# A change to a kernel

A Trainium2 kernel in raw Bass. Each change is traced through the code before it is run; then its result is given, and at the end why.

## The inputs

From the reference program:

~~~python
D_MODEL = 1024
BATCH = 1
SEQ = 128
DEPTH = 2
DEC_BATCH = 1
DEC_SEQ = 256
PAST_LEN = 128
GRID_W = 64
ROPE_BASE = 10000.0
EPS = 1e-6
Q_BLOCK = 128
MLA_HEADS = 8
MLA_NOPE = 64
MLA_ROPE = 32
MLA_V = 64
MLA_Q_RANK = 384
MLA_KV_RANK = 256
GQA_HEADS = 8
GQA_KV_HEADS = 2
GQA_DIM = 64
DIFF_HEADS = 4
DIFF_DIM = 64
DIFF_V = 2 * DIFF_DIM
N_EXPERTS = 16
EXPERT_FF = 1024
CAPACITY_FACTOR = 2
N_BRANCH = 3
IN_SIZES = (MLA_Q_RANK, MLA_KV_RANK, MLA_ROPE,
            GQA_HEADS * GQA_DIM, GQA_KV_HEADS * GQA_DIM, GQA_KV_HEADS * GQA_DIM,
            DIFF_HEADS * 2 * DIFF_DIM, DIFF_HEADS * 2 * DIFF_DIM, DIFF_HEADS * DIFF_V,
            D_MODEL, D_MODEL, D_MODEL)
IN_COLS = sum(IN_SIZES)
kernel_name = 'hybrid_diffusion_mla_gqa_diffattn_ec_step'
~~~

The reference program's inputs, by name, type and shape:

~~~text
x_prompt: float32 [1, 128, 1024]
x_sample: float32 [1, 256, 1024]
cache_mla_ckv: float32 [1, 2, 128, 256]
cache_mla_kpe: float32 [1, 2, 128, 32]
cache_gqa_k: float32 [1, 2, 128, 2, 64]
cache_gqa_v: float32 [1, 2, 128, 2, 64]
cache_diff_k: float32 [1, 2, 128, 4, 128]
cache_diff_v: float32 [1, 2, 128, 4, 128]
c: float32 [1, 1024]
c_ctx: float32 [1024]
w_ada: float32 [2, 1024, 6144]
b_ada: float32 [2, 6144]
norm1: float32 [2, 1024]
norm2: float32 [2, 1024]
w_in: float32 [2, 1024, 6048]
mla_q_norm: float32 [2, 384]
mla_kv_norm: float32 [2, 256]
mla_w_uq: float32 [2, 384, 768]
mla_w_uk: float32 [2, 256, 8, 64]
mla_w_uv: float32 [2, 256, 8, 64]
gqa_q_norm: float32 [2, 64]
gqa_k_norm: float32 [2, 64]
diff_lam_q1: float32 [2, 64]
diff_lam_k1: float32 [2, 64]
diff_lam_q2: float32 [2, 64]
diff_lam_k2: float32 [2, 64]
diff_subln: float32 [2, 128]
w_br_mla: float32 [2, 512, 1024]
w_br_gqa: float32 [2, 512, 1024]
w_br_diff: float32 [2, 512, 1024]
w_out: float32 [2, 1024, 1024]
w_router: float32 [2, 1024, 16]
w_gate: float32 [2, 16, 1024, 1024]
w_up: float32 [2, 16, 1024, 1024]
w_down: float32 [2, 16, 1024, 1024]
final_norm: float32 [1024]
~~~

## The kernel

This version passes the check below. Parts that the changes do not touch are left out, as marked.

~~~python
from contextlib import ExitStack
import math
import numpy as np
import concourse.bass as bass
from concourse import mybir
F32 = mybir.dt.float32
ALU = mybir.AluOpType
ACT = mybir.ActivationFunctionType
AX = mybir.AxisListType.X
P = 128
D = 1024
KC = D // P
DEPTH = 2
NT = 3
TOK = NT * P
# ... lines 16 to 19 left out
NE, FF = 16, 1024
CAP_S, CAP_P = 32, 16
CAP = CAP_S + CAP_P
XW = 64
ATT = 2976
SLOTS = 8
SLOT = 2048
# ... lines 27 to 30 left out
EXP_UNITS = 12
ALL_EXP = NE * EXP_UNITS
GE = 4
NG = NE // GE
BF = 512
ZA_W, ZG_W, ZD_W = 672, 768, 1536
# ... lines 37 to 41 left out
C_COS = C_ONE + P
# ... lines 43 to 50 left out
def constants(w):
# ... lines 52 to 56 left out
    at = C_COS
    tables = []
    for width in (64, 32):
        half = width // 4
        freqs = (np.float32(10000.0) ** (-np.arange(half, dtype=np.float32) / np.float32(half))).astype(np.float32)
# ... lines 62 to 72 left out
    for layer in range(DEPTH):
        c[:, C_LAM + 2 * layer] = lam_init(layer)
        c[:, C_LAM + 2 * layer + 1] = 1.0 - lam_init(layer)
        at = C_COLS + 64 * layer
        for name, n in (("norm1", KC), ("norm2", KC), ("b_ada", 6 * KC)):
            c[:, at:at + n] = np.asarray(w[name])[layer].reshape(n, P).transpose(1, 0)
# ... lines 79 to 81 left out
    c[:, C_COND:C_COND + KC] = np.asarray(w["c_ctx"]).reshape(KC, P).transpose(1, 0)
    c[:, C_COND + KC:C_W] = np.asarray(w["c"]).reshape(KC, P).transpose(1, 0)
# ... lines 84 to 87 left out
    def at(self, layer, n):
        return layer * self.per + (n + self.base)
# ... lines 90 to 95 left out
for _j, (_kind, _) in enumerate(JOBS):
    MAPS += [(_j, m) for m in range(1 if _kind == "mla" else 2)]
    OUTS += [(_j, m) for m in range(2 if _kind == "gqa" else 1)]
MAP_AT = {jm: n for n, jm in enumerate(MAPS)}
OUT_AT = {jm: n for n, jm in enumerate(OUTS)}
# ... lines 101 to 135 left out
USERS = [("c0", t, h) for t in range(NT) for h in range(2)]
# ... lines 137 to 148 left out
USER_AT = {u: n for n, u in enumerate(USERS)}
# ... lines 150 to 159 left out
def user_banks():
    fill_of = {u: (i, len(FILL[i]) - k) for i in range(NJ) for k, u in enumerate(FILL[i])}
    bank, before, latest, holder = [], [], {6: -2, 7: -1}, {}
    for n, user in enumerate(USERS):
# ... lines 164 to 168 left out
        bank.append(b)
        before.append(holder.get(b))
        latest[b], holder[b] = n, n
    return bank, before
# ... lines 173 to 183 left out
for _u in range(4):
    PLAN += [("ada", 0, 2 * _u), ("c0", _u), ("ada", 0, 2 * _u + 1)] if _u == 0 else \
        [("ada", 0, 2 * _u), ("ada", 0, 2 * _u + 1), ("c0", _u)]
# ... lines 187 to 194 left out
UNIT = {u: n for n, u in enumerate(PLAN)}
def placed(extra):
    place, order, uses, loads, last = {}, [], [0] * (SLOTS + extra), [0] * (SLOTS + extra), {}
    def put(layer, units, slots):
        loads[slots[0]] += 1
        for unit, slot in zip(units, slots):
            place[layer, unit] = slot, slots[0], loads[slots[0]], uses[slot] + 1
        order.append((layer, units, slots, [uses[slot] for slot in slots]))
        for slot in slots:
            uses[slot] += 1
            last[slot] = len(order)
    for layer in range(DEPTH):
# ... lines 207 to 209 left out
        whole = body.index(("ada", 1, KC - 1))
        turn = [n % SLOTS for n in range(whole)] + [4]
        turn += [(5, 0, 1, 2, 4, 3)[n % RING] for n in range(len(body) - len(turn))]
        for unit, n in zip(body, turn):
            put(layer, [unit], [ring[n]])
        at = [place[layer, u][0] for u in body[-RING:]]
# ... lines 216 to 222 stand in the diff
        else:
            turn = sooner + [11] + later + last_open
        for slot in (sooner + later if layer + 1 < DEPTH else turn) + turn:
            of, unit = ahead.pop(0) if ahead else (layer, experts.pop(0))
            put(of, [unit], [slot])
        once_more = turn if layer + 1 < DEPTH else []
# ... lines 229 to 231 left out
        for slot in once_more:
            put(layer, [experts.pop(0)], [slot])
        n = 0
        while experts:
            slots = turn[n % len(turn)]
            n += 1
            for part in [slots] if len(experts) > 12 else [[slot] for slot in slots[:len(experts)]]:
# ... lines 239 to 244 stand in the diff
        return 2 * ZA_W
    if kind in ("c1", "c2"):
        return 2 * 768
    if kind == "uq":
        return 768 * (2 if unit[1] == 0 else 1)
    return SLOT
def packed_attention(w):
    out = np.zeros((DEPTH, ATT_UNITS, P, SLOT), np.float32)
    w_ada = w["w_ada"].reshape(DEPTH, KC, P, 3, SLOT)
    w_in = w["w_in"].reshape(DEPTH, KC, P, -1).transpose(0, 2, 1, 3)
    w_uq = w["mla_w_uq"].reshape(DEPTH, QR // P, P, -1).transpose(0, 2, 1, 3)
    w_br = [w[f"w_br_{n}"].reshape(DEPTH, 4, P, D).transpose(0, 2, 1, 3) for n in ("mla", "gqa", "diff")]
    w_out = w["w_out"].reshape(DEPTH, KC, P, D).transpose(0, 2, 1, 3)
    for n, unit in enumerate(PLAN):
        kind, u = unit[0], unit[1]
        two = slice(2 * u, 2 * u + 2)
        if kind == "ada":
            part = w_ada[:, unit[2], :, u]
        elif kind in ("scale2", "gain2"):
            c = 1024 * (kind == "gain2")
            part = w_ada[:, two, :, 2, c:c + 1024].transpose(0, 2, 1, 3)
        elif kind == "c0":
            part = w_in[:, :, two, 0:ZA_W]
        elif kind == "c1":
            part = w_in[:, :, two, ZA_W:ZA_W + ZG_W]
        elif kind == "c2":
            c = ZA_W + ZG_W + 768 * (u // 4)
            part = w_in[:, :, 2 * (u % 4):2 * (u % 4) + 2, c:c + 768]
        elif kind == "uq":
            part = w_uq[:, :, two]
        elif kind.startswith("gate"):
            c = ATT + D * int(kind[4]) + 256 * u
            part = w_in[:, :, :, c:c + 256]
        elif kind.startswith("br"):
# ... lines 279 to 281 left out
        part = part.reshape(DEPTH, P, -1)
        out[:, n, :, 0:part.shape[2]] = part
    first = w["w_ada"][0].reshape(KC, P, 6, KC, P)[:, :, 0:2]
    for k in range(KC):
        out[0, UNIT["ada", 0, k]] = first[:, :, :, k].transpose(1, 0, 2, 3).reshape(P, SLOT)
    return out.reshape(DEPTH, ATT_UNITS * P, SLOT)
def packed_experts(w):
    parts = [w[n].reshape(DEPTH, NE, 4, 2, P, D).transpose(0, 1, 2, 4, 3, 5) for n in ("w_gate", "w_up", "w_down")]
    units = np.stack(parts, 2).reshape(DEPTH, ALL_EXP, P, SLOT)
    out = np.zeros((DEPTH, ALL_EXP, P * SLOT), np.float32)
    for layer, group, _, _ in placed(EXTRAS)[1]:
# ... lines 293 to 298 stand in the diff
def packed_vectors(w):
    out = np.zeros((DEPTH, P, VEC_W), np.float32)
    def put(at, x):
        out[:, :, at:at + x.shape[-1]] = x
        return at + x.shape[-1]
    at = 0
    for name in ("mla_q_norm", "mla_kv_norm", "gqa_q_norm", "gqa_k_norm", "diff_lam_q1", "diff_lam_q2", "diff_lam_k1",
                 "diff_lam_k2"):
        at = put(at, w[name][:, None, :])
    at = put(at, w["w_router"].reshape(DEPTH, KC, P, NE).transpose(0, 2, 1, 3).reshape(DEPTH, P, KC * NE))
    put(at, w["diff_subln"][:, :, None])
    at = VECS["cached"]
    for name in ("mla_ckv", "mla_kpe", "gqa_k", "gqa_v", "diff_k", "diff_v"):
        at = put(at, w["cache_" + name][0].reshape(DEPTH, P, -1))
    for name in ("mla_w_uk", "mla_w_uv"):
        at = put(at, w[name].reshape(DEPTH, 2, P, 512).transpose(0, 2, 1, 3).reshape(DEPTH, P, 1024))
    assert at == VECS["bias"]
    for j in range(4):
        for s in range(2):
            out[:, 32 * j + s, at:at + BF] = w["b_ada"][:, 2048 + BF * j:2048 + BF * j + BF]
            out[:, 32 * j + s, at + BF:at + BF + 256] = w["b_ada"][:, 5120 + 256 * j:5120 + 256 * j + 256]
# ... lines 320 to 324 left out
def backbone(nc, a):
    ctx = ExitStack()
    with ctx:
        arena = ctx.enter_context(nc.sbuf_tensor("arena", [P, 36800], F32))
        ring = ctx.enter_context(nc.sbuf_tensor("ring", [P, SLOTS, SLOT], F32))
        PS = ctx.enter_context(nc.psum_tensor("banks", [P, 8, BF], F32))
        def at(start, *shape):
            n = int(np.prod(shape))
            v = arena[:, start:start + n]
            names = "abcd"[:len(shape)]
            if len(shape) == 1:
                return v
            return v.rearrange(f"p ({' '.join(names)}) -> p {' '.join(names)}",
                               **{x: s for x, s in zip(names, shape)})
        hT = at(0, KC, TOK)
        XN = at(3072, NT, D)
        MG = at(3072, KC, TOK)
# ... lines 342 to 358 left out
        XN2 = at(9696, NT, D)
# ... lines 360 to 363 left out
        TMP = at(14816, 2, BF)
        SQG = at(3072, NT, 640)
        G1 = at(12768, 2, D)
# ... lines 367 to 373 left out
        YS = [at(5120, D), at(0, D)]
        AC = at(14816, BF)
        AT = at(15328, 4, P)
        DD = at(8192, NT, GE, CAP_S)
        DGT = [at(8576, TOK), at(8960, TOK)]
        AFT = at(8576, TOK)[0:NE]
        G2 = at(33760, BF)
        WK = at(8960, TOK)[0:NE]
        SN = at(14336, TOK)[0:NE]
        XG = at(12768, KC * GE * CAP + XW - CAP)
        AFF = at(9344, NT, NE)
# ... lines 385 to 390 stand in the diff
        X = at(28128, NT, D)
        GNQ = at(31200, QR)
        GNK = at(31584, KVR)
        GGQ = at(31840, 64)
        GGK = at(31904, 64)
        GNS, VEC, CTX, UKVS = at(31200, 768), at(34688 + C_W, 385), at(26080, 1568), at(15840, SLOT)
        ROW1 = at(31968, BF)
        ROW2 = at(32480, 256)
        ROW0 = at(33248, BF)
# ... lines 400 to 445 left out
        def columns(slot, q, h):
            c = TOK * q + HALF * h
            return slots[slot][:, 0:1536].rearrange("p (k n) -> p k n", k=2)[:, :, c:c + HALF]
# ... lines 449 to 452 left out
        def column_terms(units, f, q):
            b11, b12 = ([columns(units[u], q, h) for u in range(2)] for h in range(2))
            b21, b22 = ([columns(units[u], q, h) for u in range(2, 4)] for h in range(2))
# ... lines 456 to 458 left out
        def blocks(slot):
            w = slots[slot].rearrange("p (k n) -> p k n", k=KC)
            return w[:, 0:4, 0:P], w[:, 4:8, 0:P], w[:, 0:4, P:2 * P], w[:, 4:8, P:2 * P]
        def sem(name, per=0, base=0):
            return Signal(ctx.enter_context(nc.semaphore(name)), per, base)
        slots = [ring[:, i] for i in range(SLOTS)] + [at(c, SLOT) for c in EXTRA]
        assert len(EXTRA) == EXTRAS
        filled = [sem(f"filled{i}") for i in range(len(slots))]
        used = [sem(f"used{i}") for i in range(len(slots))]
        place, order = placed(EXTRAS)
        def span(group):
            if len(group) == 1:
                return slots[group[0]]
            if group[0] < SLOTS:
                return ring[:, group[0]:group[0] + 2].rearrange("p s n -> p (s n)")
            first, second = (EXTRA[i - SLOTS] for i in group)
            assert second == first + SLOT
            return at(first, 2 * SLOT)
        def held(g, e, c):
            first = c * GE * CAP + e * CAP
            return XG[:, first:first + XW]
# ... lines 480 to 505 left out
        sqd_ok, recd_ok, rootd_ok, ot2_ok = sem("sqd_ok", 4), sem("recd_ok", 1), sem("rootd_ok", 1), sem("ot2_ok", 1)
        sums_ok, gate_ok, tokens_ok = sem("sums_ok", 11), sem("gate_ok", 11), sem("tokens_ok", 3)
        tiles_ok, two_ok = sem("tiles_ok", 2), sem("two_ok", 6)
        rows_out, gain_out, g1_in, g2_in = sem("rows_out", 32), sem("gain_out", 64), sem("g1_in", 16), sem("g2_in", 64)
        x1_half, x1_ok, silu_ok = sem("x1_half", NT), sem("x1_ok", NT), sem("silu_ok", NE)
        shift_mm, shift_ok = sem("shift_mm", 2), sem("shift_ok", 2)
# ... lines 512 to 518 stand in the diff
        dgt_mm, dgt_ok = sem("dgt_mm", NG), sem("dgt_ok", NG)
        gu_mm = sem("gu_mm", 2 * NE)
        sig_ok, ac_ok, at_mm, at_ok = sem("sig_ok", NE), sem("ac_ok", NE, 1), sem("at_mm", NE, 1), sem("at_ok", NE)
        y_mm, y_ok = sem("y_mm", NE), sem("y_ok", NE, 1)
        comb_mm, comb_ok = sem("comb_mm", 6 * NG, 1), sem("comb_ok", 6 * NG, 1)
        dve_chain, pool_chain = sem("dve_chain", DVE_LINKS), sem("pool_chain", POOL_LINKS)
        yp_ok, gain_ok, prompt_ok = sem("yp_ok", 1), sem("gain_ok"), sem("prompt_ok")
# ... lines 526 to 529 left out
        def gather_prompt_bank(g, c):
            w = GE * CAP_P
# ... lines 532 to 542 left out
        def _(sp):
            sp.dma_start(CST[:, C_SEL:C_W], a["constants"][:, C_SEL:C_W]).then_inc(cond_in.s, 16)
            sp.dma_start(X[:, 0], a["x_prompt"].rearrange("b p d -> (b p) d")).then_inc(x_in[0].s, 16)
# ... lines 546 to 555 left out
            for of, units, group, taken in order:
                if units is None:
                    l, waiting = l + 1, dict(ready)
                    continue
                unit = units[0]
                if unit == ("c0", 0) and l == 0:
                    sp.dma_start(CST[:, 0:C_SEL], a["constants"][:, 0:C_SEL]).then_inc(const_in.s, 16)
                    for t in range(1, NT):
                        sp.dma_start(X[:, t], a["x_sample"].rearrange("b (t p) d -> t p (b d)", p=P)[t - 1])\
                            .then_inc(x_in[t].s, 16)
                for i, use in zip(group, taken):
                    if use:
                        sp.wait_ge(used[i].s, use)
                    if i in waiting and (unit[0] in ("expert", "gain2") or of > l):
                        apart(sp)
                        for signal, count in waiting.pop(i):
                            sp.wait_ge(signal.s, signal.at(l, count))
                i = group[0]
                if unit[0] == "expert":
# ... lines 575 to 580 stand in the diff
                    if unit in (("c0", 3), ("c1", 3)):
                        if l and unit[0] == "c0":
                            sp.wait_ge(comb_mm.s, comb_mm.at(l, 0))
                        for name, dst in (("norms", GNS), ("small", VEC), ("cached", CTX)) if unit[0] == "c0" else \
                                (("keyval", UKVS), ("bias", BR)):
                            c = VECS[name]
                            sp.dma_start(dst, a["w_vec"][l, :, c:c + dst.shape[1]]).then_inc(late_in.s, 16)
            sp.dma_start(FNG, a["final_norm"].rearrange("(o n) -> o n", o=1).to_broadcast([P, D]))\
              .then_inc(fn_in.s, 16)
            sp.wait_ge(prompt_ok.s, 1)
            sp.dma_start(a["y_prompt"].rearrange("b p d -> (b p) d"), XN[:, 0]).then_inc(y_out.s, 16)
            for t in range(1, NT):
                sp.wait_ge(xn_ok.s, xn_ok.at(DEPTH, t))
                sp.dma_start(a["y_sample"].rearrange("b (t p) d -> t p (b d)", p=P)[t - 1], XN[:, t])\
                  .then_inc(y_out.s, 16)
            sp.wait_ge(y_out.s, 16 * NT)
            sp.wait_ge(stored_a.s, 32 * DEPTH)
            sp.wait_ge(stored_g.s, 32 * DEPTH)
            sp.wait_ge(stored_d.s, 32 * DEPTH)
        @block.gpsimd
        def _(pool):
# ... lines 602 to 606 left out
            def rotate(l, z, heads, width, t):
                c0 = C_COS + 192 * t + (0 if width == 64 else 128)
                half = width // 4
                cos = CST[:, c0:c0 + width].rearrange("p (o n) -> p o n", o=1).to_broadcast([P, heads, width])
                sin = CST[:, c0 + width:c0 + 2 * width].rearrange("p (x h n) -> p x h n", x=2, h=2)
# ... lines 612 to 615 left out
                for h in range(2):
                    for x in range(2):
                        src = z[:, :, (2 * x + 1 - h) * half:(2 * x + 2 - h) * half]
                        sx = sin[:, x, h, :].rearrange("p (o n) -> p o n", o=1).to_broadcast([P, heads, half])
# ... lines 620 to 622 left out
            def tile_sums(l, sums):
                if sums is TS:
# ... lines 625 to 631 left out
            def column_sums(l, f, q):
                if f == GQA:
                    pool.wait_ge(user_mm.s, user_mm.at(l, USER_AT["c1", 0, 1] + 1))
                elif f:
                    pool.wait_ge(user_mm.s, user_mm.at(l, USER_AT["two", 0, q, M4] + 1))
                elif q:
                    pool.wait_ge(score_mm.s, score_mm.at(l, MAP_AT[7, 0] + 1))
                units = [place[l, second_unit(f, u)] for u in range(4)]
                for i, first, load, _ in units:
                    pool.wait_ge(filled[first].s, 16 * load)
                b11, b12, b21, b22, (t1, t2, t3, t4) = column_terms([i for i, _, _, _ in units], f, q)
# ... lines 643 to 658 left out
            def weight_sums(l, b, u):
                s1, s2, s4 = SUMS[sums_place(b, u)]
                i, first, load, _ = place[l, (f"gate{b}", u)]
                if (b, u) == (1, 0):
                    pool.wait_ge(user_mm.s, user_mm.at(l, USER_AT["two", 1, 1, M4] + 1))
                elif gate_count(b, u) == 1:
                    pool.wait_ge(mod_t.s, mod_t.at(l, 1))
                elif (b, u) == (0, 2):
                    pool.wait_ge(tr_mm.s, tr_mm.at(l, 3))
                    pool.wait_ge(stored_a.s, stored_a.at(l, 32))
                elif (b, u) == (1, 1):
# ... lines 670 to 675 left out
                pool.wait_ge(filled[first].s, 16 * load)
# ... lines 677 to 682 left out
            for l in range(DEPTH):
                links[0] = 0
                pool.wait_ge(user_act.s, user_act.at(l, evacuated(USER_AT["c0", 2, 1])))
# ... lines 686 to 756 left out
                for h in range(2):
                    pool.dma_start(a["gate_rows"][l, 0, :, BF * h:BF * h + BF], ROW1[32 * h:32 * h + 2])\
# ... lines 759 to 770 left out
                pool.dma_start(G1.rearrange("p s n -> p (s n)"), rows[l, 0].to_broadcast([P, 2 * D])).then_inc(g1_in.s, 16)
# ... lines 772 to 778 left out
                for h in range(2):
                    for s, lo, hi in ((1, 0, CAP_S), (0, CAP_S, CAP)):
                        row = rows[l, 1][:, D * s + BF * h:D * s + BF * h + BF]
                        pool.dma_start(G2[64 * h + lo:64 * h + hi], row.to_broadcast([hi - lo, BF])).then_inc(g2_in.s, 16)
# ... lines 783 to 788 left out
        def _(act):
# ... lines 790 to 809 left out
            def user(l, key, write):
                n = USER_AT[key]
                act.wait_ge(user_mm.s, user_mm.at(l, n + 1))
                write(PS[:, 2 * key[1] + key[2] if l == 0 and key[0] == "c0" else BANK[n]]).then_inc(user_act.s, 1)
# ... lines 814 to 817 left out
            def first_row(k):
# ... lines 819 to 821 left out
                half = slice(256 * (k % 2), 256 * (k % 2) + 256)
                nc.scalar.copy(ROW0[:, half], PS[:, 6, half]).then_inc(mod_row.s, 1)
# ... lines 824 to 831 left out
            def exps(l, j):
                kind, _ = JOBS[j]
                for m in range(1 if kind == "mla" else 2):
# ... lines 835 to 840 left out
                    for r, (lo, hi, bank, c) in enumerate(((0, 384, 0, 0), (384, 512, 0, 384), (512, 896, 1, 0))):
                        ins = nc.scalar.activation(PB[:, b, lo:hi], PS[:, 2 * m + bank, c:c + hi - lo], ACT.Exp,
# ... lines 843 to 899 left out
            for l in range(DEPTH):
# ... lines 901 to 918 left out
                for t in range(NT):
# ... lines 920 to 924 left out
                    act.wait_ge(user_act.s, user_act.at(l, evacuated(USER_AT["c0", t, 1])))
# ... lines 926 to 1036 left out
        def _(dve):
# ... lines 1038 to 1194 left out
            def product(l, key):
# ... lines 1196 to 1201 left out
                if key[0] == "two":
                    z, c = (ZG, TOK * u) if b == GQA else (ZD, 768 * b + TOK * u)
                    first, second = z[:, 1, c:c + TOK], z[:, 2, c:c + TOK]
                else:
                    first, second = ((MG[:, 2 * u], MG[:, 2 * u + 1]), (SG1[:, 0], SG1[:, 1]),
                                     (SG2[:, 2 * u], SG2[:, 2 * u + 1]))[b]
                if m == M2:
                    dve.wait_ge(user_act.s, user_act.at(l, evacuated(USER_AT[key[0], b, u, M1])))
                    ins = nc.vector.tensor_tensor(first[:, 0:HALF], ps, PM1, ALU.add)
                elif m == M6:
                    link(nc.vector.tensor_tensor(PU2, ps, PM1, ALU.add), l)
                    ins = nc.vector.tensor_tensor(PM1, PU2, PM5, ALU.add)
                elif m == M3:
                    dve.wait_ge(user_dve.s, user_dve.at(l, evacuated(USER_AT[key[0], b, u, M6])))
                    ins = nc.vector.tensor_tensor(first[:, HALF:TOK], ps, PM1, ALU.add)
                elif m == M7:
# ... lines 1218 to 1264 left out
            for l in range(DEPTH):
# ... lines 1266 to 1299 left out
                for i in range(NJ + 1):
# ... lines 1301 to 1316 left out
                    for key in FILL[i]:
# ... lines 1318 to 1321 left out
                        elif key[0] == "square":
                            mean_square(l, key[1])
                        elif key[0] in ("br0", "br1"):
                            branch(l, key)
                        elif key[0] in ("ada", "adat"):
# ... lines 1327 to 1356 left out
                def gain_rows():
                    dve.wait_ge(gain_mm.s, gain_mm.at(l, 1))
                    nc.vector.tensor_tensor(ROW0[:, 0:256], PS[:, 5 if ahead else 4, 0:256], BR[:, BF:BF + 256], ALU.add)\
# ... lines 1360 to 1365 left out
                def residual(i):
                    t = LATE[i]
                    for h in range(2):
                        n = USER_AT["out", t, h]
                        dve.wait_ge(user_mm.s, user_mm.at(l, n + 1))
                        x = X[:, t, BF * h:BF * h + BF]
                        nc.vector.scalar_tensor_tensor(out=TMP[:, h], in0=PS[:, BANK[n]], scalar=0.5,
                                                       in1=G1[:, min(t, 1), BF * h:BF * h + BF], op0=ALU.mult,
# ... lines 1374 to 1379 left out
                    if i == 2:
                        positions_out(0)
                        dispatch_part(0, 1, 2).then_inc(early_ok.s, 1)
# ... lines 1383 to 1385 left out
                    nc.vector.tensor_scalar(r, ST[:, t:t + 1], 1.0 / D, EPS, ALU.mult, ALU.add)\
# ... lines 1387 to 1392 left out
                def affinities(i):
                    t0, nt = STREAMS[i][0], len(STREAMS[i])
                    dve.wait_ge(router_mm.s, router_mm.at(l, i + 1))
# ... lines 1396 to 1428 left out
                def dispatch_part(g, t0, nt):
                    pos = POS[:, t0:t0 + nt, GE * g:GE * g + GE].rearrange("p t (e o) -> p t e o", o=1)\
                        .to_broadcast([P, nt, GE, CAP_S])
                    iota = IOTA.rearrange("p (o q s) -> p o q s", o=1, q=1).to_broadcast([P, nt, GE, CAP_S])
# ... lines 1433 to 1439 left out
                nc.vector.memset(XG[:, KC * GE * CAP:], 0.0).then_inc(pad_ok.s, 1)
# ... lines 1441 to 1445 left out
                def gather_out(g):
                    for c in range(1, KC, 2):
                        dve.wait_ge(gather_mm.s, gather_mm.in_group(l, g, gathered(g, c)))
                        held_c = XG[:, c * GE * CAP:(c + 1) * GE * CAP].rearrange("p (e s) -> p e s", e=GE)
                        if g:
                            nc.vector.tensor_scalar(held_c[:, :, 0:CAP_S],
                                                    gather_sample_bank(g, c).rearrange("p (e s) -> p e s", e=GE),
                                                    AA[:, 1, 1, c:c + 1], MODC[:, 1, 24 + c:25 + c], ALU.mult, ALU.add)
                        nc.vector.tensor_scalar(held_c[:, :, CAP_S:CAP],
                                                gather_prompt_bank(g, c).rearrange("p (e s) -> p e s", e=GE),
                                                AA[:, 1, 0, c:c + 1], MODC[:, 0, 24 + c:25 + c], ALU.mult, ALU.add)\
                            .then_inc(gather_dve.s, 1)
                def gates(g):
                    aff = AFF[:, :, GE * g:GE * g + GE].rearrange("p t (e o) -> p t e o", o=1)\
                        .to_broadcast([P, NT, GE, CAP_S])
                    if g == 0:
                        dve.wait_ge(early_ok.s, early_ok.at(l, 1))
                    dve.wait_ge(disp_ok.s, disp_ok.in_group(l, g, 1))
# ... lines 1464 to 1470 stand in the diff
                dve.wait_ge(g2_in.s, g2_in.at(l, 64))
                for g in range(NG):
                    for e in range(GE):
                        dve.wait_ge(sig_ok.s, sig_ok.in_group(l, g, e + 1))
                        nc.vector.tensor_tensor(AC, PS[:, e % 2], AC, ALU.mult).then_inc(silu_ok.s, 1)
# ... lines 1476 to 1481 stand in the diff
                        if e + 1 == GE and g + 1 < NG:
                            gather_out(g + 1)
                            gates(g + 1)
# ... lines 1485 to 1490 stand in the diff
                            for h in range(2):
                                ins = nc.vector.tensor_tensor(y[32 * e:32 * e + hi - lo, BF * h:BF * h + BF],
                                                              PS[64 * h + lo:64 * h + hi, 5],
                                                              G2[64 * h + lo:64 * h + hi], ALU.mult)
                        ins.then_inc(y_ok.s, 1)
                    def add(n):
                        t, h = n // 2, n % 2
                        x = X[:, t, BF * h:BF * h + BF]
# ... lines 1499 to 1523 left out
        def _(pe):
            def arrived(l, *unit):
                i, first, load, _ = place[l, unit]
                pe.wait_ge(filled[first].s, 16 * load)
                return i
# ... lines 1529 to 1533 left out
            def user_bank(l, key):
                n = USER_AT[key]
                m = BEFORE[n]
                if m is not None and (l or USERS[m][0] != "c0"):
# ... lines 1538 to 1557 left out
            def router(l, n):
# ... lines 1559 to 1561 left out
                bank, col = 0, NE * max(t - 1, 0)
                for k in range(KC):
                    ins = pe.matmul(PS[:, bank, col:col + NE], H2[:, k], WA[:, min(t, 1), k],
# ... lines 1565 to 1567 left out
                if n:
                    ins.then_inc(router_mm.s, 1)
            def affinity_turn(l, i):
                pe.wait_ge(aff_ok.s, aff_ok.at(l, i + 1))
                for n, t in enumerate(STREAMS[i]):
# ... lines 1573 to 1575 left out
            def position_turn(l, i):
                pe.wait_ge(pos_ok.s, pos_ok.at(l, i + 1))
                apart(pe)
                for n, t in enumerate(STREAMS[i]):
                    ins = turn(PS[:, 0, 64 + NE * n:64 + NE * n + NE], SN[:, P * t:P * t + P], NE)
                ins.then_inc(pos_t.s, 1)
            def ada_block(l, i, k, ps):
                n = arrived(l, "ada", i, k)
                for j in range(4):
                    ins = pe.matmul(ps[32 * j:32 * j + 32], SC[:, k], slots[n][:, BF * j:BF * j + BF],
# ... lines 1586 to 1597 left out
            def first_rows(k):
                n = arrived(0, "ada", 0, k)
                if k >= 2:
                    pe.wait_ge(mod_row.s, k - 1)
                half = slice(256 * (k % 2), 256 * (k % 2) + 256)
                for i in range(2):
                    for j in range(4):
                        b = 2 * j + i
                        ins = pe.matmul(PS[32 * j:32 * j + 32, 6, half], SC[:, b], slots[n][:, 256 * b:256 * b + 256],
# ... lines 1607 to 1611 left out
            def first_cols(k):
                pe.wait_ge(mod_row.s, k + 1)
                for i in range(2):
                    c0 = 256 * (k % 2) + P * i
                    ins = pe.matmul(PS[:, 7, 4 * k + 2 * i:4 * k + 2 * i + 2], ROW0[:, c0:c0 + P], SEL, start=True, stop=True)
# ... lines 1617 to 1619 left out
            def first_project(k, t):
# ... lines 1621 to 1626 left out
                n = arrived(0, "c0", k // 2)
                for h in range(2):
                    c0 = (k % 2) * ZA_W + 336 * h
                    ins = pe.matmul(PS[:, 2 * t + h, 0:336], hT[:, k, P * t:P * t + P], slots[n][:, c0:c0 + 336],
# ... lines 1631 to 1637 left out
                elif k % 2 and t == NT - 1:
                    ins.then_inc(used[n].s, 1)
            def half_ada(l, kind, ps, k):
                n = arrived(l, kind, k // 2)
                for j in range(4):
                    c0 = 1024 * (k % 2) + 256 * j
                    ins = pe.matmul(ps[32 * j:32 * j + 32, 0:256], SC[:, k], slots[n][:, c0:c0 + 256],
# ... lines 1645 to 1649 left out
                elif k % 2:
# ... lines 1651 to 1656 left out
            def project(l, key, units, stride, width, col, t, last):
                ps = user_bank(l, key)
                for k in range(KC):
                    if key[0] == "c0" and key[2] == 0:
# ... lines 1661 to 1664 left out
                    if k % 2 == 0:
                        n = arrived(l, *units[k // 2])
                    c0 = (k % 2) * stride + col
                    ins = pe.matmul(ps[:, 0:width], hT[:, k, P * t:P * t + P], slots[n][:, c0:c0 + width],
# ... lines 1669 to 1676 left out
            def gate(l, b, c):
                ps = user_bank(l, (f"gate{b}", c))
                n = arrived(l, f"gate{b}", c // 2)
                w = slots[n].rearrange("p (k n) -> p k n", k=KC)
# ... lines 1681 to 1688 left out
            def product(l, key):
                b, u, m = key[1:]
                ps = user_bank(l, key)
                n = arrived(l, f"gate{b}", u)
# ... lines 1693 to 1698 left out
                lhs, rhs = {M5: (s1, T1), M1: (a11, b11), M2: (a12, b21), M6: (s2, T2), M3: (s4, b22), M7: (s3, T3),
                            M4: (a22, T4)}[m]
                for k in range(4):
                    ins = pe.matmul(ps[:, 0:HALF], lhs[:, k], rhs[:, k], start=k == 0, stop=k == 3)
# ... lines 1703 to 1707 left out
            def two(l, key):
                f, q, m = key[1:]
                ps = user_bank(l, key)
                units = [arrived(l, *second_unit(f, u)) for u in range(4)]
# ... lines 1712 to 1715 left out
                b11, _, b21, b22, sums = column_terms(units, f, q)
# ... lines 1717 to 1719 left out
                lhs, rhs = {M5: (s1, t1), M1: (a11, b11), M2: (a12, b21), M6: (s2, t2), M3: (s4, b22), M7: (s3, t3),
                            M4: (a22, t4)}[m]
                done = {M1: units[0:2], M3: units[2:4]}.get(m) if q else None
                for k in range(4):
                    ins = pe.matmul(ps[:, 0:HALF], lhs[:, k], rhs[k], start=k == 0, stop=k == 3)
                    if k == 0:
                        settle(ins)
                    if done and k == 1:
                        ins.then_inc(used[done[0]].s, 1)
                ins.then_inc(user_mm.s, 1)
                if done:
                    owed.append(done[1])
# ... lines 1732 to 1735 left out
            def branch(l, b, c):
                ps = user_bank(l, (f"br{b}", c))
                n = arrived(l, f"br{b}", c // 4)
# ... lines 1739 to 1743 left out
                w = slots[n].rearrange("p (k n) -> p k n", k=4)
# ... lines 1745 to 1753 left out
            def borrow(l, i, key):
                b = BANK[USER_AT[key]]
                if b < 6 and BEFORE[USER_AT[key]] is None:
                    if i + 1 == NJ:
                        done = (pt_act, pt_dve)[b - 4]
                        pe.wait_ge(done.s, done.at(l, OUT_AT[i - 1, 0] + 1))
                    elif b == 4:
# ... lines 1761 to 1763 left out
            def fill(l, key):
# ... lines 1765 to 1768 left out
                elif kind == "c2":
                    half, q = key[1] // 6, key[1] % 2
                    project(l, key, [("c2", 4 * half + u) for u in range(4)], 768, 384, 384 * q, 0, False)
                elif kind == "two":
# ... lines 1773 to 1793 left out
            def prep(l, j):
# ... lines 1795 to 1810 left out
                elif kind == "gqa":
                    if i == 0:
                        pe.wait_ge(gq_ok.s, gq_ok.at(l, 1))
                        for kt, src in enumerate((ZG[:, 0, G_K:G_K + 128], CTX_GK, ZG[:, 1, G_K:G_K + 128],
# ... lines 1815 to 1820 left out
                else:
# ... lines 1822 to 1824 left out
                    for kt, src in enumerate((ZD[:, 0, k0:k0 + P], CTX_DK[:, P * i:P * i + P], ZD[:, 1, k0:k0 + P],
# ... lines 1826 to 1830 left out
            def scores(l, j):
# ... lines 1832 to 1849 left out
                for bank, c0, t0, k0, k1 in ((0, 0, P, P, NKEY), (0, 384, 0, 0, P), (1, 0, 2 * P, P, NKEY)):
                    for m in range(2):
                        r = slice(64 * m, 64 * m + 64)
                        ins = settle(pe.matmul(PS[:, 2 * m + bank, c0:c0 + k1 - k0], q[r, t0:t0 + P], k[r, k0:k1],
                                               start=True, stop=True))
                        if bank == 1:
                            ins.then_inc(score_mm.s, 1)
            def turn_probs(l, j):
                for m in range(2 if JOBS[j][0] == "gqa" else 1):
                    n = OUT_AT[j, m]
                    pe.wait_ge(prob_ok.s, prob_ok.at(l, n + 1))
                    first, second = turn_banks(n)
                    for b in (first, second):
                        at_b = last_on(j, b)
                        if at_b is not None:
                            freed = user_dve if by_dve(USERS[at_b]) else user_act
                            pe.wait_ge(freed.s, freed.at(l, evacuated(at_b)))
                    if first == 4 and j + 1 < NJ:
                        pe.wait_ge(prep_act.s, prep_act.at(l, j + 2))
                        pe.wait_ge(prep_dve.s, prep_dve.at(l, key_preps(j + 1)))
                    elif first == 4:
# ... lines 1871 to 1873 left out
                    settle(turn(PS[:, first, 0:P], p[:, 384:512]))
                    for q, at_q in enumerate((0, 512)):
                        turn(PS[:, first, P * (q + 1):P * (q + 2)], p[:, at_q:at_q + P])
                    for kt in range(1, 3):
                        for q, at_q in enumerate((0, 512)):
# ... lines 1879 to 1881 left out
            def values(l, j):
# ... lines 1883 to 1890 left out
                for r, (job, m) in enumerate(values_of(j)):
# ... lines 1892 to 1894 left out
                    elif kind == "gqa":
# ... lines 1896 to 1910 left out
            for free in (router_mm, at_mm, comb_mm):
                pe.sem_inc(free.s, 1)
            pe.wait_ge(cond_ok.s, 1)
            for l in range(DEPTH):
# ... lines 1915 to 1934 left out
                else:
                    norm_turn(l, 0)
                    units = [("c0", u) for u in range(4)]
                    for t in range(NT):
                        for h in range(2):
                            project(l, ("c0", t, h), units, ZA_W, 336, 336 * h, t, (t, h) == (2, 1))
# ... lines 1941 to 1952 left out
                for c in range(2):
                    k0 = Z_KV + P * c
                    for kt, src in enumerate((ZA[:, 0, k0:k0 + P], CTX_CKV[:, P * c:P * c + P], ZA[:, 1, k0:k0 + P],
# ... lines 1956 to 1959 left out
                for kt, src in enumerate((ZA[:, 0, Z_PE:Z_PE + ROPE], CTX_KPE, KPR[:, 0], KPR[:, 1])):
# ... lines 1961 to 1963 left out
                for t in range(NT):
                    for h in range(2):
                        ps = user_bank(l, ("q", t, h))
                        for k in range(3):
                            n = arrived(l, "uq", k // 2)
                            c0 = (k % 2) * 768 + 384 * h
                            ins = pe.matmul(ps[:, 0:384], CQT[:, k, P * t:P * t + P],
                                            slots[n][:, c0:c0 + 384], start=k == 0, stop=k == 2)
# ... lines 1972 to 2016 left out
                def next_ada(first, last):
                    if l + 1 < DEPTH:
                        for k in range(first, last):
# ... lines 2020 to 2022 left out
                def gain(first, last):
                    for k in range(first, last):
# ... lines 2025 to 2032 left out
                def out(ps, t, h, k):
                    n = arrived(l, "wout", k // 2)
                    c0 = (k % 2) * D + BF * h
                    ins = pe.matmul(ps, MG[:, k, P * t:P * t + P], slots[n][:, c0:c0 + BF], start=k == 0,
# ... lines 2037 to 2064 left out
                def gather_sample(g, c):
                    if c < 2:
# ... lines 2067 to 2070 left out
                        else:
                            pe.wait_ge(early_ok.s, early_ok.at(l, 1))
                            pe.wait_ge(xn_t.s, xn_t.at(l, 2))
                    elif g:
# ... lines 2075 to 2084 left out
                def gates_turn(g):
                    pe.wait_ge(gated_ok.s, gated_ok.in_group(l, g, 1))
                    pe.wait_ge(gather_act.s, gather_act.in_group(l, g, 4))
                    if g:
                        pe.wait_ge(comb_ok.s, comb_ok.in_group(l, g, 0))
                    for t in range(NT):
# ... lines 2091 to 2105 stand in the diff
                        owed.append(i)
                position_turn(l, 0)
                if l + 1 < DEPTH:
                    next_ada(5, 6)
                else:
                    gain(0, 3)
# ... lines 2112 to 2132 left out
                for g in range(NG):
                    for e in range(GE):
# ... lines 2135 to 2147 left out
                        if e + 1 == GE and g + 1 < NG:
# ... lines 2149 to 2162 left out
                    if g + 1 < NG:
                        pe.wait_ge(gather_act.s, gather_act.in_group(l, g + 1, 4))
                        pe.wait_ge(gather_dve.s, gather_dve.in_group(l, g + 1, 4))
                        pe.wait_ge(y_ok.s, y_ok.in_group(l, g, GE))
                    else:
                        pe.wait_ge(yp_ok.s, yp_ok.at(l, 1))
                    for n in range(6):
                        t, h = n // 2, n % 2
                        if n == 2 and g + 1 == NG:
                            pe.wait_ge(y_ok.s, y_ok.in_group(l, g, GE))
                        pe.wait_ge(comb_ok.s, comb_ok.in_group(l, g, max(n - 1, 0) if g + 1 < NG else 0))
                        w = DGT[g % 2][:, P * t:P * t + P]
                        for c, c1 in ((0, 256), (256, BF)) if n == 0 else ((0, BF),):
                            ins = pe.matmul(combine_bank(g, n)[:, c:c1], w, YS[0 if t else 1][:, BF * h + c:BF * h + c1],
# ... lines 2177 to 2190 left out
def kernel(**inputs):
# ... lines 2192 to 2199 left out
    for name, pack, of in (("w_att", packed_attention, _ATT), ("w_exp", packed_experts, _EXP), ("w_vec", packed_vectors, _VEC)):
# ... lines 2201 to 2205 left out
    args["gate_rows"] = nc.dram_tensor("gate_rows", (DEPTH, 2, 2, D), F32, kind="Internal").ap()
# ... lines 2207 to 2211 left out
~~~

## The check

Each version is built for the chip and then run in the instruction-level simulator with its race detector on. The run must end, and the outputs must be finite and agree with the reference within bounds. A version can fail by a data race, a semaphore race, a deadlock, NaN or inf, wrong values, a read of memory that it has not written, or a refusal by the build. The simulator fills memory that was never written with NaN and refuses most reads of bytes that still belong to an earlier tile. The race detector takes semaphore waits and drains, with what follows from them, as order. Queue order serves between TensorE's matmuls and transposes, except in the row-tile case below; on another engine it does not order a compute instruction's write after an earlier compute instruction's read, whatever the distance. It also counts as data races, when nothing orders them, two engines on one PSUM bank and 32-partition quadrant, reads included; two matmuls from different row tiles of one tiling mode into one bank and quadrant; and two Pool instructions in which different Q7 cores both read or both write the same 16 partitions, the cores being counted from each operand's start partition. A wait on an engine's compute instruction covers its earlier compute instructions. Most reads of SBUF or PSUM bytes last written under another tensor's name are refused, padding included.

## Change 1, to the kernel above

~~~diff
--- before.py
+++ after.py
@@ -216,7 +216,7 @@
         ahead = [(layer, ("gain2", u)) for u in range(4)]
         if layer + 1 < DEPTH:
             ahead += [(layer + 1, ("ada", 0, k)) for k in range(KC)]
-        experts = [("expert", n) for n in range(ALL_EXP)]
+        experts = [("expert", n) for n in range(ALL_EXP) if n != ASIDE]
         sooner, later, last_open = [9, 10, 8, 16, 6, 7, 15, 17], at[0:2] + [12, 13], at[2:6] + [14]
         if layer + 1 < DEPTH:
             turn = sooner + [11] + later[0:1] + last_open + later[1:]
@@ -239,6 +239,7 @@
                 put(layer, [experts.pop(0) for _ in part], part)
         order.append((layer, None, None, None))
     return place, order
+ASIDE, ASIDE_BEHIND = 7, 18
 def unit_width(unit):
     kind = unit[0]
     if kind == "c0":
@@ -293,6 +294,7 @@
         if group and group[0][0] == "expert":
             n, m = group[0][1], len(group)
             out[layer, n:n + m] = units[layer, n:n + m].transpose(1, 0, 2).reshape(m, P * SLOT)
+    out[:, ASIDE] = units[:, ASIDE].reshape(DEPTH, P * SLOT)
     return out.reshape(DEPTH, ALL_EXP * P * SLOT)
 VECS = {"norms": 0, "small": 768, "cached": 1156, "keyval": 2724, "bias": 4772}
 VEC_W = 5540
@@ -385,6 +387,7 @@
         POS = at(9392, NT, NE)
         LG = at(9440, NT, NE)
         M8 = at(9488, 8)[0:NE]
+        HALVES = [YS[0], YS[1]]
         EXTRA = [17888, 19936, 21984, 31200, 6144, 15840, 3072, 1024, 24032, 26080]
         H2 = at(0, KC, P)
         FNG = at(11744, D)
@@ -512,7 +515,7 @@
         router_mm, logit_ok, aexp_ok, aff_ok = (sem("router_mm", 2, 1), sem("logit_ok", 2), sem("aexp_ok", 2),
                                                 sem("aff_ok", 2))
         aff_t, pos_ok, pos_t, disp_ok = sem("aff_t", 2), sem("pos_ok", 2), sem("pos_t", 2), sem("disp_ok", NG)
-        early_ok = sem("early_ok", 1)
+        early_ok, halves_in, clear_ok = sem("early_ok", 1), sem("halves_in", 32), sem("clear_ok", 1)
         gated_ok, pad_ok = sem("gated_ok", NG), sem("pad_ok", 1)
         sample_mm = sem("sample_mm", 2)
         gather_mm, gather_act, gather_dve = sem("gather_mm", KC * NG), sem("gather_act", 4 * NG), sem("gather_dve", 4 * NG)
@@ -575,6 +578,11 @@
                     c0, c1 = unit[1] * P * SLOT, (unit[1] + len(units)) * P * SLOT
                     sp.dma_start(span(group), a["w_exp"][l, c0:c1].rearrange("(p n) -> p n", p=P))\
                         .then_inc(filled[i].s, 16)
+                    if unit[1] == ASIDE_BEHIND:
+                        sp.wait_ge(router_mm.s, router_mm.at(l, 2))
+                        both = a["w_exp"][l, ASIDE * P * SLOT:(ASIDE + 1) * P * SLOT].rearrange("(p n) -> p n", p=P)
+                        for n, half in enumerate(HALVES):
+                            sp.dma_start(half, both[:, D * n:D * n + D]).then_inc(halves_in.s, 16)
                 else:
                     w = unit_width(unit)
                     sp.dma_start(slots[i][:, 0:w], w_att[of, UNIT[unit], :, 0:w]).then_inc(filled[i].s, 16)
@@ -1464,7 +1472,6 @@
                     dve.wait_ge(gather_mm.s, gather_mm.in_group(l, g, KC))
                     nc.vector.tensor_tensor(DD, DD, aff, ALU.mult).then_inc(gated_ok.s, 1)
                 gather_out(0)
-                nc.vector.memset(YS[1], 0.0)
                 gates(0)
                 if l + 1 < DEPTH:
                     first_cols(l + 1)
@@ -1476,6 +1483,8 @@
                         dve.wait_ge(silu_ok.s, silu_ok.in_group(l, g, e + 1))
                         dve.wait_ge(gu_mm.s, gu_mm.in_group(l, g, 2 * e + 2))
                         nc.vector.tensor_tensor(AC, AC, PS[:, 2 + e % 2], ALU.mult).then_inc(ac_ok.s, 1)
+                        if (g, e) == (0, 0):
+                            nc.vector.memset(YS[1], 0.0).then_inc(clear_ok.s, 1)
                         if e == 0 and g + 1 < NG:
                             dve.wait_ge(dgt_mm.s, dgt_mm.in_group(l, g, 1))
                             dispatch_part(g + 1, 0, NT).then_inc(disp_ok.s, 1)
@@ -1485,6 +1494,8 @@
                         dve.wait_ge(y_mm.s, y_mm.in_group(l, g, e + 1))
                         if e == 0:
                             dve.wait_ge(comb_mm.s, comb_mm.in_group(l, g, 0))
+                        if (g, e) == (0, 0):
+                            dve.wait_ge(clear_ok.s, clear_ok.at(l, 1))
                         for y, s, lo, hi in ((YS[1], 0, CAP_S, CAP), (YS[0], 1, 0, CAP_S)):
                             if (g, e, s) == (NG - 1, GE - 1, 1):
                                 ins.then_inc(yp_ok.s, 1)
@@ -2091,15 +2102,22 @@
                         ins = settle(turn(PS[:, 6, P * t:P * t + P], DD[:, t].rearrange("p e s -> p (e s)")))
                     ins.then_inc(dgt_mm.s, 1)
                 def wide(g, e, first, u, lhs, bank, done):
-                    i = arrived(l, "expert", (g * GE + e) * EXP_UNITS + first + u)
+                    n = (g * GE + e) * EXP_UNITS + first + u
+                    if n == ASIDE:
+                        pe.wait_ge(halves_in.s, halves_in.at(l, 32))
+                        i, parts = None, HALVES
+                    else:
+                        i = arrived(l, "expert", n)
+                        parts = [slots[i][:, 0:D], slots[i][:, D:2 * D]]
                     for k in range(2 * u, 2 * u + 2):
                         for h in range(2):
-                            c0 = (k % 2) * D + BF * h
-                            ins = pe.matmul(PS[64 * h:64 * h + 64, bank], lhs(k), slots[i][:, c0:c0 + BF],
+                            ins = pe.matmul(PS[64 * h:64 * h + 64, bank], lhs(k), parts[k % 2][:, BF * h:BF * h + BF],
                                             start=k == 0, stop=k == KC - 1)
                             if (k, h) == (0, 0):
                                 settle(ins)
-                    if u < 3:
+                    if i is None:
+                        ins.then_inc(done.s, 1)
+                    elif u < 3:
                         ins.then_inc(used[i].s, 1)
                     else:
                         ins.then_inc(done.s, 1)
~~~

### Trace

1. Hunks in order.
 - `experts` skips n = 7, so later units move one place up.
 - New constants 7 and 18.
 - `packed_experts` writes row 7 directly.
 - `HALVES` names YS[0] (columns 5120..6143) and YS[1] (0..1023).
 - New semaphores `halves_in` (32 per layer) and `clear_ok` (1 per layer).
 - SP, after the load of unit 18, waits on `router_mm` and issues two DMAs.
 - DVE loses the early memset of YS[1] and gains one at (g, e) = (0, 0) with an increment, plus a wait before the first Y writes.
 - PE `wide` takes unit 7 from `HALVES`.

2. Packing. `units[:, ASIDE]` is [2, 128, 2048], and `.reshape(DEPTH, P * SLOT)` fits `out[:, 7]`. SP reads `a["w_exp"][l, 7*P*SLOT : 8*P*SLOT]` as [128, 2048] and puts columns 0..1023 in YS[0] and 1024..2047 in YS[1]. The group loop could touch row 7 only through a group spanning 6 and 8. Units 6 and 8 are put alone in the first rounds, so no such group arises. The data is right.

3. Which operands does unit 7 feed? For e = 0 the units are 0..3, 4..7 and 8..11. n = 7 is the second set with u = 3, so k = 6, 7. `parts[6 % 2]` is YS[0] and `parts[7 % 2]` is YS[1], with slices 0:512 and 512:1024. The old column `(k % 2) * D + BF * h` names the same values. All operands are SBUF and fp32. The output bank and flags are unchanged.

4. Does `i = None` leak into the release list? The branch `if i is None:` gives one `done` increment. The `owed.append(i)` sits at the indentation of the `else` body, so it is skipped. `settle` is reached only at (k, h) = (0, 0), not at k = 6. Elsewhere `settle` is called on many matmuls with no append between (those in `scores`), so an empty list is already a normal state. The count of `gu_mm` stays 2 per expert.

5. Where does unit 18 sit in the load order? Layer 0: `ahead` has 4 + 8 = 12 units, filling sooner (8) and later (4). The next 18 slots of `turn` get experts 0..6, 8..18, and 18 is the last, in slot 13 (later[3]). Layer 1: 4 gains and experts 0..6, 8..14 fill 18 slots; then 15, 16, 17, 18 go to 9, 10, 8, 16. So 18 is issued alone in both layers and `unit[1] == ASIDE_BEHIND` hits once a layer.

6. Can SP block on something that needs unit 7? In layer 0 slot 13 last held ("ada", 0, 7) of the next layer, released by `next_ada`. In layer 1 slot 16 last held ("gain2", 3), released by `gain` at k = 7. PE shows `next_ada(5, 6)` and `gain(0, 3)` after `position_turn(l, 0)`, before the expert loop; the remaining turns are in lines 2112 to 2132 or later, which are left out. If they stand before `for g in range(NG)`, unit 18 frees without unit 7. On the other side DVE waits `g2_in.at(l, 64)`, which needs the gain rows, and calls `first_cols(l + 1)`, both before its expert loop; this fits those turns preceding the experts. Nothing printed closes a cycle.

7. The `router_mm` wait. `sem("router_mm", 2, 1)`, one initial `sem_inc`, and increments for n = 1 and 2 make `at(l, 2)` equal 3 and then 5, the last router turn of that layer. No load behind it is a router input: the weights of the layer's attention and output units precede the experts in the order. The wait cannot starve the router.

8. Are the two destinations idle then? YS[1] is exactly H2 (0..1023), read by `router` as `H2[:, k]`; the third turn's last matmul carries the increment, and matmuls complete in program order. H2's writers precede those matmuls through PE's waits. YS[0] overlaps MG (3072..6143) and XN[:, 2]. MG is read by `out` on PE, ahead of the routers that need its residual. The second norm uses XN2 at 9696. SQG ends at 4991, slot 14 ends at 5119, slot 12 starts at 6144 and slot 15 is 1024..3071, so none reaches either half. Lines 342 to 373 hide some names, none printed in use here.

9. Do older users collide? In layer 1 the combine reads of layer 0 are earlier PE instructions than the layer 1 routers, so the same wait covers them. DVE's Y writes were waited for by PE through `y_ok`.

10. Two DMAs share `halves_in`. Could 32 be met early? Each adds 16, and the wait asks for the sum of both; the Trainium skill's DMA page says an intermediate count tells nothing but the full one does. Layer 1's DMAs start only after a layer 1 router on PE, past the layer 0 wait. No foreign increment can meet it.

11. The moved memset. DVE first executes `dve.wait_ge(gu_mm.s, gu_mm.in_group(l, g, 2 * e + 2))`, value 2 for e = 0. That increment is on the last matmul of unit 7, so PE's reads of both halves are finished, and PE had waited for the DMAs. The clear is ordered after both.

12. The Y writes. DVE waits `y_mm`, then `clear_ok.at(l, 1)`, so the write after the memset on the same engine has a semaphore. YS[0] has no clear, but four experts of 32 rows cover all 128 partitions before combine. YS[1] gets 16 of every 32 rows and the zeros supply the rest. Later groups rewrite the same rows, so the zeros persist.

13. Parity. The remaining experts become odd in number. `slots[:len(experts)]` serves a single last unit, any pair stays consecutive in n, and `packed_experts` and SP both follow `order`. `arrived` and `used` follow `place`.

14. Forecast. The riskiest access is the DMA into YS[1] over H2, closed by `sp.wait_ge(router_mm.s, router_mm.at(l, 2))`; its overwriting by the memset is closed by `gu_mm`. The residual doubt is a cycle through unit 18's slot in unprinted turns, and an unseen name over 5120..6143. The printed lines point to a pass.

Verdict before the run: it passes the check (chance of passing: 79 in 100).

### Result

The version passed the check. It also gave the right result on a Trainium2 chip.

## Why change 1 passed

A near version failed with a data race:

~~~text
RaceCondition: Single-core race (core 0)
WRITE(arena) without proper synchronization with prior op WRITE(arena) which is DVE instruction #555, but this WRITE is only synchronized with DVE instructions through #554.
Prior Instruction I-4147 : DVE Memset out=[dt.float32@arena_set:[[36800, 128], [1, 1024]]] mode=Const constant=0 
Current Instruction I-4152 : DVE TensorTensor wait:S[comb_mm]>=1 out=[dt.float32@arena_set:[[36800, 16], [1, 512]]] in=[dt.float32@banks_set+133632:[[4096, 16], [1, 512]], dt.float32@arena_set+1211360:[[36800, 16], [1, 512]]] op=AluOpType.mult 
~~~

From that version to this one:

~~~diff
--- before.py
+++ after.py
@@ -516,5 +516,5 @@
                                                 sem("aff_ok", 2))
         aff_t, pos_ok, pos_t, disp_ok = sem("aff_t", 2), sem("pos_ok", 2), sem("pos_t", 2), sem("disp_ok", NG)
-        early_ok, halves_in = sem("early_ok", 1), sem("halves_in", 32)
+        early_ok, halves_in, clear_ok = sem("early_ok", 1), sem("halves_in", 32), sem("clear_ok", 1)
         gated_ok, pad_ok = sem("gated_ok", NG), sem("pad_ok", 1)
         sample_mm = sem("sample_mm", 2)
@@ -1485,5 +1485,5 @@
                         nc.vector.tensor_tensor(AC, AC, PS[:, 2 + e % 2], ALU.mult).then_inc(ac_ok.s, 1)
                         if (g, e) == (0, 0):
-                            nc.vector.memset(YS[1], 0.0)
+                            nc.vector.memset(YS[1], 0.0).then_inc(clear_ok.s, 1)
                         if e == 0 and g + 1 < NG:
                             dve.wait_ge(dgt_mm.s, dgt_mm.in_group(l, g, 1))
@@ -1495,4 +1495,6 @@
                         if e == 0:
                             dve.wait_ge(comb_mm.s, comb_mm.in_group(l, g, 0))
+                        if (g, e) == (0, 0):
+                            dve.wait_ge(clear_ok.s, clear_ok.at(l, 1))
                         for y, s, lo, hi in ((YS[1], 0, CAP_S, CAP), (YS[0], 1, 0, CAP_S)):
                             if (g, e, s) == (NG - 1, GE - 1, 1):
~~~

The place most easily broken is YS[1], whose zeroing moves from before the expert loop to (g, e) = (0, 0), because the buffer now first carries half of unit 7. Two orders are needed. The clear must follow PE's reads of the half: `dve.wait_ge(gu_mm.s, gu_mm.in_group(l, g, 2 * e + 2))` stands before it, and unit 7 ends the second `wide` of expert 0. The first Y writes must follow the clear, though both run on DVE.

The near version lacks only the semaphore `clear_ok`: its declaration, `.then_inc(clear_ok.s, 1)` and the guarded `dve.wait_ge(clear_ok.s, clear_ok.at(l, 1))`. Its message names the pair: Memset I-4147 (DVE instruction #555) over 1024 columns at the arena's start, which is YS[1], and TensorTensor I-4152, 16 partitions by 512 columns, waiting on `comb_mm`; that write was "only synchronized with DVE instructions through #554". So `y_mm` and `comb_mm` did not cover the memset, and `clear_ok` does.

The rule comes from the message and the check's description: the checker wants a wait that covers the earlier write, or an explicit drain, between two DVE writes of the same bytes. The Vector engine page measures stale same-engine reads without a semaphore; it gives no write-after-write case. In the kernel before the change the clear stood before `gates(0)`, and DVE's own `dve.wait_ge(silu_ok.s, silu_ok.in_group(l, g, e + 1))`, on an increment by a later DVE instruction, stood between it and the first Y writes; the moved clear comes after that wait.

The trace in hindsight. Step 12 decided it: "so the write after the memset on the same engine has a semaphore". Step 11 closes the other side with `gu_mm`, value 2 for e = 0.

Recounted: 12 ahead units plus 18 slots place units 0..6 and 8..18 in layer 0, ending in slot 13; `router_mm.at(l, 2)` is 3 and then 5; `halves_in` grows by 32 a layer.

Steps 4, 6, 7 and 8 lean partly on left-out lines: `settle`'s body, the later `next_ada` and `gain` turns, the early order of units, and arena names over 5120..6143. The pass settles these doubts for the simulator: no cycle through unit 18's slot and no conflict on either half. The chip run separately gave the right result.

To carry over. When a clear of a buffer is moved next to writes of the same buffer on the same Vector queue, check that a semaphore incremented by the clear itself, or by a later compute instruction of that engine, is waited on before those writes, or that an explicit drain stands between.
